# A change to a kernel

A Trainium2 kernel in Tile. Each change is traced through the code before it is run; then its result is given, and at the end why.

## The inputs

From the reference program:

~~~python
D_MODEL = 1024
BATCH = 1
SEQ = 512
DEPTH = 2
N_META = 16
BLOCK = 128
META_PAD = BLOCK - N_META
RMS_EPS = 1e-6
NEG_INF = -1e30
LRU_WIDTH = D_MODEL // 2
LRU_HEADS = 8
LRU_BLOCK_W = LRU_WIDTH // LRU_HEADS
CONV_W = 4
LRU_C = 8.0
ATT_HEADS = 8
ATT_KV_HEADS = 2
ATT_HEAD_DIM = 64
WINDOW = 128
ROPE_THETA = 500000.0
ROT_DIM = ATT_HEAD_DIM // 4
Q_WIDTH = ATT_HEADS * ATT_HEAD_DIM
KV_WIDTH = ATT_KV_HEADS * ATT_HEAD_DIM
AB_IN_WIDTH = 2 * LRU_WIDTH + Q_WIDTH + 2 * KV_WIDTH
AB_OUT_WIDTH = LRU_WIDTH + Q_WIDTH
SPLIT_AB = (LRU_WIDTH, 2 * LRU_WIDTH, 2 * LRU_WIDTH + Q_WIDTH, 2 * LRU_WIDTH + Q_WIDTH + KV_WIDTH)
RET_HEADS = 4
RET_QK_DIM = D_MODEL // RET_HEADS
RET_V_DIM = 2 * D_MODEL // RET_HEADS
RET_THETA = 10000.0
RET_IN_WIDTH = 6 * D_MODEL
SPLIT_RET = (D_MODEL, 2 * D_MODEL, 4 * D_MODEL)
D_FF = -(-8 * D_MODEL // (3 * 256)) * 256
F32 = jnp.float32
N_MIXERS = 2
N_A_LAYERS = (DEPTH + 1) // 2
N_B_LAYERS = DEPTH // 2
GDN_HEADS = 8
GDN_DK = 128
def setup_inputs(seed=0):
    out = dict(first_inputs(seed))
    for name, value in second_inputs(seed + 1).items():
        if name != "x":
            out[name + "_2"] = value
    return out
def setup_inputs(seed=0):
    import zlib
    import numpy as np
    out = dict(_drawn_inputs(seed))
    spreads = {}
    factors = {'mix_norm_ab': 3.649,
     'lru_b_a': 8.0,
     'lru_b_i': 8.0,
     'q_norm': 8.0,
     'k_norm': 8.0,
     'attn_sinks': 64.0,
     'norm_mix_2': 5.546,
     'norm_ffn_2': 4.189,
     'gdn_out_norm_2': 7.702,
     'dsw_q_norm_2': 23.528,
     'dsw_k_norm_2': 8.0,
     'mix_norm_ret': 3.031,
     'ffn_norm': 3.259,
     'rel_bias_2': 5.294}
    for name, (base, spread) in spreads.items():
        noise = np.random.default_rng([zlib.crc32(name.encode()), seed]).standard_normal(out[name].shape)
        drawn = base * np.exp(spread * noise) if base else spread * noise
        out[name] = __import__('jax').numpy.asarray(drawn.astype(out[name].dtype))
    for name, factor in factors.items():
        out[name] = (out[name] * factor).astype(out[name].dtype)
    return out
~~~

## The kernel

This version passes the check below. Parts that the changes do not touch are left out, as marked.

~~~python
import math
from contextlib import ExitStack, contextmanager
import numpy as np
import concourse.bass as bass
import concourse.tile as tile
from concourse import mybir
from concourse._compat import with_exitstack
F32 = mybir.dt.float32
F32R = mybir.dt.float32r
AF = mybir.ActivationFunctionType
OP = mybir.AluOpType
AX = mybir.AxisListType
PSUM = bass.MemoryType.PSUM
D = 1024
KD = D // 128
S = 512
NM = 16
T = S + NM
HT = T // 2
NFF = 22
EPS = 1e-6
NEG = -1e30
# ... lines 23 to 28 stand in the diff
    for name, n in parts:
        VEC[name] = at
        at += n
    VEC["n"] = at
_layout_vec([
    ("gain_ab", 8), ("gain_f0", 8), ("gain_ret", 8), ("gain_f1", 8),
# ... lines 35 to 37 left out
    ("gconv", 96), ("gout", 1), ("b_ada", 96), ("dq", 1), ("dk", 1)
])
class Net:
    def __init__(self, ctx, tc, A):
        self.tc, self.nc, self.A = tc, tc.nc, A
# ... lines 43 to 72 stand in the diff
    def split(self, hi, lo, src):
        self.nc.scalar.activation(hi, src, AF.Copy)
        self.nc.vector.tensor_sub(lo, src, hi.bitcast(F32))
    def _split_tile(self, s):
        if s not in self.wsplit:
            src = self.wp.tile([128, 1024], F32, name="wraw", tag="wraw", bufs=3)
            self.nc.sync.dma_start(src, self.A["wstream"][s])
            hi = self.wp.tile([128, 1024], F32R, name="whi", tag="whi", bufs=4)
            lo = self.wp.tile([128, 1024], F32R, name="wlo", tag="wlo", bufs=4)
            self.nc.scalar.activation(hi, src, AF.Copy)
            self.lo_eng.tensor_tensor(lo, src, hi.bitcast(F32), op=OP.subtract)
            self.wsplit[s] = (hi, lo)
            self.wsplit.pop(s - 8, None)
        return self.wsplit[s]
    def blocks(self, n):
        out = []
        for i in range(self.wpos, self.wpos + n):
            hi, lo = self._split_tile(i // 8)
            c = (i % 8) * 128
            out.append((hi[:, c:c + 128], lo[:, c:c + 128]))
        self.wpos += n
        return out
    def mm3(self, ps, wb, acts, start=True, stop=True):
        n = len(wb)
        mm = self.nc.tensor.matmul
        for k in range(n):
            (wh, wl), (ah, al) = wb[k], acts[k]
# ... lines 100 to 113 stand in the diff
            wbs = [self.blocks(nk) for _ in group]
            pss = [self.psum() for _ in group] if shared else None
            for (t0, n) in tk:
                for gi, g in enumerate(group):
                    ps = pss[gi][:, t0:t0 + n] if shared else self.psum()[:, :n]
                    self.mm3(ps, wbs[gi], acts(t0, n))
                    if not (whole and shared):
                        evict(g, t0, n, ps)
                    elif (t0, n) == tk[-1]:
                        evict(g, 0, t0 + n, pss[gi][:, :t0 + n])
            m += len(group)
    def sq_add(self, acc, m, lo, n, first):
        nc = self.nc
        x = self.X[:, m, lo:lo + n]
        if first:
            nc.scalar.activation(acc[:, lo:lo + n], x, AF.Square)
        else:
            sq = self.tmp()
            nc.scalar.activation(sq[:, :n], x, AF.Square)
            nc.vector.tensor_add(acc[:, lo:lo + n], acc[:, lo:lo + n], sq[:, :n])
    def rstd(self, sq, n, groups, mul, add):
        nc, G = self.nc, groups
        at = list(range(0, n - 127, 128)) + ([n - 128] if n % 128 else [])
        m = len(at) * G
# ... lines 138 to 144 stand in the diff
            wide = self.tp.tile([128, 640], F32, name="wide", tag="wide" + self.cur, bufs=2)[:, :m * 64]
            nc.vector.tensor_copy(wide.rearrange("p (g c) -> p g c", c=64), col[:, :m, None].to_broadcast([128, m, 64]))
        out = []
        for i, t in enumerate(at):
            src = col[:, i:i + 1].to_broadcast([128, 128]) if G == 1 else wide[:, i * 128:i * 128 + 128]
            o = t
            if t + 128 > 512:
                ps, o = self.aux(), 0
                out.append((512, n - 512, ps[:, 512 - t:n - t]))
            nc.tensor.transpose(ps[:, o:o + 128], src, self.ident)
            if not out:
                out.append((0, min(n, 512), ps[:, :min(n, 512)]))
        return out
    def normed(self, acc, hs, gain, t0, n, xo, shift=None):
        nc = self.nc
        rows = acc if isinstance(acc, list) else [(t0, n, self.rstd(acc[:, xo + t0:xo + t0 + n], n, 1, 1.0 / D, EPS)[0][2])]
        for k in range(KD):
            hi, lo = hs[k]
            t = self.tmp()
            for r0, rn, row in rows:
                a, b = max(r0, t0), min(r0 + rn, t0 + n)
                if a < b:
                    nc.vector.scalar_tensor_tensor(t[:, a - t0:b - t0], self.X[:, k, xo + a:xo + b], gain[:, k:k + 1],
                                                   row[:, a - r0:b - r0], op0=OP.mult, op1=OP.mult)
            if shift is None:
                self.split(hi[:, t0:t0 + n], lo[:, t0:t0 + n], t[:, :n])
            else:
                sh = shift[:, k:k + 1]
                nc.scalar.activation(hi[:, t0:t0 + n], t[:, :n], AF.Identity, bias=sh)
                nc.vector.scalar_tensor_tensor(lo[:, t0:t0 + n], t[:, :n], sh, hi[:, t0:t0 + n].bitcast(F32),
                                               op0=OP.add, op1=OP.subtract)
    def act_tile(self):
        return (self.ap.tile([128, self.wact], F32R, name="ahi", tag="ahi", bufs=self.nact),
                self.ap.tile([128, self.wact], F32R, name="alo", tag="alo", bufs=self.nact))
# ... lines 179 to 193 left out
        nc.vector.tensor_mul(a, a, c)
        nc.vector.tensor_scalar(b, z, -1.0 if negate else 1.0, 0.0, op0=OP.mult, op1=OP.max)
        nc.vector.scalar_tensor_tensor(out, a, 2.0, b, op0=OP.mult, op1=OP.add)
def load_consts(N):
# ... lines 198 to 205 stand in the diff
    nc.vector.memset(one, 1.0)
    halves = N.const.tile([128, 2], F32, name="halves")
    nc.vector.memset(halves, 0.0)
    nc.vector.memset(halves[:64, 0:1], 1.0)
    nc.vector.memset(halves[64:, 1:2], 1.0)
    N.part = {1: one, 2: halves}
    N.mhalf = N.const.tile([128, 10], F32, name="mhalf")
    nc.vector.memset(N.mhalf, -0.5)
    N.mods = [N.const.tile([128, 48], F32, name=f"mod{i}") for i in range(2)]
    N.acc = N.const.tile([128, T], F32, name="acc")
def sl(tiles):
    return lambda t0, n: [(a[:, t0:t0 + n], b[:, t0:t0 + n]) for a, b in tiles]
def ffn(N, hs, T_, xo, gate_col, last=False, bg=None):
    nc = N.nc
    half = NFF // 2
    toks = H528 if T_ == T else FULL
    stt = H528 if T_ == T else H512
    for ph in range(2):
        hid = []
        gates = {}
        def evict_up(m, t0, n, ps):
            j = m // 2
            if m % 2 == 0:
                gates[j, t0] = sg = N.tmp()
                nc.scalar.activation(sg[:, :n], ps, AF.Silu)
                return
            if len(hid) <= j:
                hid.append(N.act_tile())
                if bg is not None:
                    bg.step(2 if j % 2 else 3)
            hi, lo = hid[j]
            sg = gates.pop((j, t0))
            nc.vector.tensor_mul(sg[:, :n], sg[:, :n], ps)
# ... lines 239 to 245 stand in the diff
        nc = N.nc
        self.c = pool.tile([128, D], F32, name="cond")
        nc.gpsimd.dma_start(self.c, N.A["c"].to_broadcast([128, D]))
        nc.scalar.activation(self.c, self.c, AF.Silu)
        self.mod = N.mods[layer]
    def step(self, n):
        N, nc = self.N, self.N.nc
        if self.at == 48:
            return
        for m in range(self.at, min(self.at + n, 48)):
            r = self.pool.tile([128, D], F32, name="araw", bufs=4)
            nc.gpsimd.dma_start(r, N.A["w_ada"][self.layer, m])
            nc.vector.scalar_tensor_tensor(r, r, 1.0, self.c, op0=OP.mult, op1=OP.mult, accum_out=self.mod[:, m:m + 1])
        self.at = min(self.at + n, 48)
        if self.at == 48:
            nc.vector.tensor_add(self.mod, self.mod, N.vec("b_ada", 48 * self.layer, 48))
            for i, name in ((8, f"mix{self.layer}"), (32, f"ffn{self.layer}")):
                sc = self.mod[:, i:i + 8]
                nc.vector.scalar_tensor_tensor(sc, sc, 1.0, N.vec(name, 0, 8), op0=OP.add, op1=OP.mult)
def residual(N, m, t0, n, ps, xo, gate_col, final):
    nc = N.nc
    x = N.X[:, m, xo + t0:xo + t0 + n]
# ... lines 268 to 270 left out
        nc.vector.scalar_tensor_tensor(x, ps, gate_col[:, m:m + 1], x, op0=OP.mult, op1=OP.add)
    if final:
        N.sq_add(N.acc, m, xo + t0, n, m == 0)
def layer_ab(N, ctx):
# ... lines 275 to 287 stand in the diff
    nc.gpsimd.dma_start(mask, A["c_swa"])
    mm16 = pl.tile([16, 16], F32, name="mm16")
    nc.gpsimd.dma_start(mm16, A["c_swa_meta"])
    sinks = pl.tile([128, 8], F32, name="sinks")
    nc.gpsimd.dma_start(sinks, A["sinks"].to_broadcast([128, 8]))
    wa = pl.tile([128, 4, 128], F32, name="wa")
    nc.gpsimd.dma_start(wa, A["lru_wa"])
    wi = pl.tile([128, 4, 128], F32, name="wi")
# ... lines 296 to 302 stand in the diff
            nc.scalar.activation(qkv[:, m, t0:t0 + n], ps, AF.Copy)
        elif m < 10:
            nc.scalar.activation(xp[:, m - 6, 3 + t0:3 + t0 + n], ps, AF.Copy)
        else:
            nc.scalar.activation(gt[:, m - 10, t0:t0 + n], ps, AF.Copy)
    shuf = [(i + 8) % 16 if i < 16 else i for i in range(32)]
    vt = pl.tile([128, 5, 128], F32, name="vt")
    def normed_rotary(q, g):
        sq = N.tmp()
        nc.scalar.activation(sq, q, AF.Square)
        for t0, n, rs in N.rstd(sq, T, 2, 1.0 / 64, EPS):
# ... lines 314 to 325 left out
        nc.vector.tensor_copy(vt[:16, 0], pv[:16, :128])
    def prepare(m):
        with N.strand("b"):
            if m == 1:
# ... lines 330 to 336 stand in the diff
        k = qkv[:, 0]
        def meta():
            sm = pl.tile([16, 8, 16], F32, name="sm")
            for kv in range(2):
# ... lines 341 to 347 left out
            nc.vector.reduce_max(mst[:, 0], sm, AX.X)
# ... lines 349 to 353 left out
            nc.vector.reduce_sum(mst[:, 2], sm, AX.X)
# ... lines 355 to 366 left out
            pr = ps[:, :64].rearrange("p (j q) -> p j q", j=4)
            N.split(yah[:, :, 0:16], yal[:, :, 0:16], pr)
        def scores(b, kv):
            q0 = 16 + b * 128
            nk = 144 if b == 0 else 272
            r = kv * 64
            s = wk.tile([128, 4, 272], F32, name="s", bufs=3)
            for j in range(4):
                ps = N.aux()
                if b > 1:
                    nc.tensor.matmul(ps[:, 0:16], qkv[r:r + 64, 2 + j, q0:q0 + 128], k[r:r + 64, 0:16], start=True, stop=True)
                    nc.tensor.matmul(ps[:, 16:nk], qkv[r:r + 64, 2 + j, q0:q0 + 128], k[r:r + 64, q0 - 128:q0 + 128],
                                     start=True, stop=True)
                else:
                    nc.tensor.matmul(ps[:, :nk], qkv[r:r + 64, 2 + j, q0:q0 + 128], k[r:r + 64, 0:nk], start=True, stop=True)
# ... lines 382 to 387 left out
            st = wk.tile([128, 5, 4], F32, name="st")
            sk = sinks[:, kv * 4:kv * 4 + 4]
            nc.vector.reduce_max(st[:, 0], s[:, :, :nk], AX.X)
            nc.vector.tensor_max(st[:, 0], st[:, 0], sk)
            nc.vector.tensor_scalar(st[:, 1], st[:, 0], -1.0, None, op0=OP.mult)
            for j in range(4):
                nc.scalar.activation(s[:, j, :nk], s[:, j, :nk], AF.Exp, bias=st[:, 1, j:j + 1],
                                     accum_out=st[:, 2, j:j + 1])
            nc.vector.tensor_sub(st[:, 3], sk, st[:, 0])
            nc.scalar.activation(st[:, 3], st[:, 3], AF.Exp)
            nc.vector.tensor_add(st[:, 3], st[:, 3], st[:, 2])
            nc.vector.reciprocal(st[:, 4], st[:, 3])
            for j in range(4):
                nc.vector.tensor_scalar(s[:, j, :nk], s[:, j, :nk], st[:, 4, j:j + 1], None, op0=OP.mult)
            return s
        def values(b, kv, s, po):
            q0 = 16 + b * 128
            nk = 144 if b == 0 else 272
            r = kv * 64
            segs = [(0, 16, 0)] + ([(16, 128, b)] if b else []) + [(nk - 128, 128, b + 1)]
            for i, (c, w, blk) in enumerate(segs):
# ... lines 409 to 411 left out
                p = wk.tile([128, 512], F32, name="pt", bufs=3)
                nc.scalar.activation(p[:w], pt[:w], AF.Copy)
                nc.tensor.matmul(po[r:r + 64], vt[:w, blk, r:r + 64], p[:w], start=i == 0, stop=i == len(segs) - 1)
            if kv == 1:
                N.split(yah[:, :, q0:q0 + 128], yal[:, :, q0:q0 + 128], po.rearrange("p (j q) -> p j q", j=4))
        ahead = []
        for i in range(10):
            if i < 8:
                ahead.append((i // 2, i % 2, scores(i // 2, i % 2)))
            if i >= 2:
                cur = ahead.pop(0)
                if cur[1] == 0:
                    po = N.aux()
# ... lines 425 to 431 stand in the diff
    N.softplus(nsp, N.vec("lam", 0, 4), pl, [128, 4], negate=True)
    nc.vector.tensor_scalar(nsp, nsp, -8.0, None, op0=OP.mult)
    def lru_gates():
        for i in range(4):
            c = xc[:, i]
            nc.vector.tensor_scalar(c, xp[:, i, 0:T], N.vec("conv_w", 4 * i), N.vec("conv_b", i), op0=OP.mult, op1=OP.add)
            for j in range(1, 4):
                nc.vector.scalar_tensor_tensor(c, xp[:, i, j:j + T], N.vec("conv_w", 4 * i + j), c,
                                               op0=OP.mult, op1=OP.add)
            for w, bias, dst in ((wa, "b_a", r), (wi, "b_i", gi)):
                for t0, n in H528:
                    ps = N.aux()
                    nc.tensor.matmul(ps[:, :n], w[:, i], c[:, t0:t0 + n], start=True, stop=True)
                    nc.scalar.activation(dst[:, i, t0:t0 + n], ps[:, :n], AF.Identity, bias=N.vec(bias, i))
    def lru():
        nc.scalar.activation(r, r, AF.Sigmoid)
        nc.scalar.activation(gi, gi, AF.Sigmoid)
        nc.gpsimd.tensor_tensor(xc, xc, gi, op=OP.mult)
        for i in range(4):
            t, u = gi[:, i], N.tmp()
# ... lines 452 to 454 left out
            nc.vector.scalar_tensor_tensor(t, u, 1.0, t, op0=OP.add, op1=OP.mult)
        nc.scalar.activation(gi, gi, AF.Sqrt, scale=-1.0)
        nc.vector.memset(gi[:, :, 0:1], 1.0)
        for i in range(4):
# ... lines 459 to 465 stand in the diff
            nc.vector.tensor_mul(t, t, gt[:, i])
            N.split(yr[i][0], yr[i][1], t)
    def project(first, n, **kw):
        N.units(n, KD, H528, lambda m, *a: evict(first + m, *a), sl(hs), **kw)
    project(0, 2, stage=2)
# ... lines 471 to 473 left out
    with N.strand("c"):
        lru_gates()
        lru()
    for m in range(2, 6):
        project(m, 1)
# ... lines 479 to 497 stand in the diff
    nc.scalar.dma_start(dec, A["c_decay"])
    h_all = lambda t0, n: [(a[:, t0:t0 + n], b[:, t0:t0 + n]) for a, b in hs]
    h_own = lambda t0, n: [(a[:, NM + t0:NM + t0 + n], b[:, NM + t0:NM + t0 + n]) for a, b in hs]
    ys = []
    def rotary(dst, half, ps, t0, c, n):
# ... lines 503 to 506 left out
        else:
            t, u = N.tmp()[:, :n], N.tmp()[:, :n]
# ... lines 509 to 512 left out
    def project(h):
# ... lines 514 to 518 left out
        N.units(2, KD, H528, lambda m, t0, n, ps: rotary(k, m, ps, t0, t0, n), h_all, stage=2 if h == 0 else 0)
        N.units(2, KD, FULL, lambda m, t0, n, ps: rotary(q, m, ps, t0, NM + t0, n), h_own)
        def evict_v(m, t0, n, ps):
            if t0 == 0:
                evict_v.raw = N.tmp()
# ... lines 524 to 529 left out
            for b in range(4):
                nc.tensor.transpose(pt[:, b * 128:b * 128 + 128], r[:, NM + b * 128:NM + b * 128 + 128], N.ident)
# ... lines 532 to 535 left out
        N.units(4, KD, H528, evict_v, h_all)
        N.units(4, KD, FULL, lambda m, t0, n, ps: nc.scalar.activation(sg[:, m], ps, AF.Silu), h_own)
        return q, k, v, vm, sg
    def attend(h, q, k, v, vm, sg):
        keys = [(k[:, :, 0:16], vm, 16, 0, dec[:16, h, 16:T])]
        for c in range(4):
            keys.append((k[:, :, NM + 128 * c:NM + 128 * c + 128], v[:, c], 128, 128 * c, dec[:, h, 0:S - 128 * c]))
        pts = []
        for i, (kk, _, w, c0, d) in enumerate(keys):
# ... lines 545 to 550 left out
            pts.append(p)
        ssq = N.tmp()
        for j in range(4):
            po = N.aux()
            for i, (_, vv, w, c0, _) in enumerate(keys):
# ... lines 556 to 559 left out
            else:
                sq = N.tmp()
                nc.scalar.activation(sq[:, :S], po, AF.Square)
                nc.vector.tensor_add(ssq[:, :S], ssq[:, :S], sq[:, :S])
        rs = N.rstd(ssq[:, :S], S, 1, 1.0 / 512, EPS)[0][2]
        for j in range(4):
            y = N.tmp()
            nc.vector.tensor_mul(y[:, :S], sg[:, j], rs)
            hi, lo = N.act_tile()
            N.split(hi[:, :S], lo[:, :S], y[:, :S])
            ys.append((hi, lo))
# ... lines 571 to 577 stand in the diff
    p1 = project(1)
    with N.strand("b"):
        attend(1, *p1)
    p2 = project(2)
    with N.strand("b"):
# ... lines 583 to 585 left out
    with N.strand("b"):
        attend(3, *p3)
    out(1)
    out(2)
    out(3, True)
def layer_gdn(N, ctx):
    nc, A, tc = N.nc, N.A, N.tc
# ... lines 593 to 603 stand in the diff
    gmask = pl.tile([128, 3, 128], F32, name="gmask")
    nc.scalar.dma_start(gmask, A["c_gmask"])
    odd = pl.tile([128, 2], F32, name="odd")
    nc.scalar.dma_start(odd, A["c_odd"])
    gate = pl.tile([128, 2, 8], F32, name="gate")
    nc.scalar.dma_start(gate.rearrange("p a h -> p (a h)"), A["gdn_gate"].to_broadcast([128, 16]))
# ... lines 610 to 612 left out
    def gates():
        wab = pl.tile([128, KD, 16], F32, name="wab", tag="w2")
        nc.scalar.dma_start(wab, A["gdn_ab"])
        wabh = pl.tile([128, KD, 16], F32R, name="wabh", tag="w3")
        wabl = pl.tile([128, KD, 16], F32R, name="wabl", tag="w1")
        N.split(wabh, wabl, wab)
# ... lines 619 to 626 left out
        tm = pl.tile([128, 4, 4, 8], F32, name="gtm", tag="w2")
# ... lines 628 to 646 left out
        rows = pl.tile([64, 128], F32, name="rows", tag="y", bufs=2)
        nc.scalar.activation(rows, pt[:64, :128], AF.Copy)
        nc.gpsimd.dma_start(drows, rows)
    def conv_silu(ps, ch, dst):
        w = lambda j: N.vec("gconv", 4 * ch + j)
        raw = N.tmp()[:, :S]
# ... lines 653 to 657 left out
    def unit_norm(x, scale):
        sq = N.tmp()
        nc.scalar.activation(sq[:, :S], x, AF.Square)
        nc.vector.tensor_mul(x, x, N.rstd(sq[:, :S], S, 1, scale, scale * EPS)[0][2])
    def group(gi):
        h0 = 4 * gi
        st = {}
        def big(name, tag=None, bufs=1):
            return pl.tile([128, 4, S], F32, name=name, tag=tag or name, bufs=bufs)
        def proj_k():
            st["k"] = k = big("k", bufs=2)
# ... lines 669 to 671 left out
            N.units(4, KD, FULL, ev, h_all, stage=2 if gi == 0 else 0, stage_toks=H512, whole=True)
        def proj_q():
            st["q"] = q = big("q", bufs=2)
# ... lines 675 to 677 left out
            N.units(4, KD, FULL, ev, h_all)
        def proj_v():
            st["vb"] = vb = big("vb")
            def ev(j, t0, n, ps):
                t = N.tmp()
                conv_silu(ps, 16 + h0 + j, t[:, :S])
                token_major(vb[:, j], t[:, :S], cols[:, 1, :, h0 + j])
            N.units(4, KD, FULL, ev, h_all)
        def proj_z():
            st["z"] = z = big("z", "k", 2) if gi == 0 else big("z", "LT")
            N.units(4, KD, FULL, lambda j, t0, n, ps: nc.scalar.activation(z[:, j], ps, AF.Silu), h_all)
        def token_major(dst, src, col):
# ... lines 690 to 692 left out
            nc.vector.tensor_mul(dst.rearrange("p (c d) -> p c d", c=4), pt.rearrange("p (c d) -> p c d", c=4),
                                 col[:, :, None].to_broadcast([128, 4, 128]))
        def decay(j):
            h = h0 + j
            row = pl.tile([128, S], F32, name="grow", tag="w2")
            chunks = lambda t: t.rearrange("p (c t) -> p c t", c=4)
            rows = drows.rearrange("(q c h) t -> q h c t", q=2, h=8)
            nc.gpsimd.dma_start(chunks(row), rows[0, h:h + 1].to_broadcast([128, 4, 128]))
# ... lines 701 to 706 left out
            nc.gpsimd.dma_start(chunks(b), rows[1, h:h + 1].to_broadcast([128, 4, 128]))
# ... lines 708 to 710 left out
        def scores():
            st["aT"] = aT = big("aT") if gi else N.X[:, 0:4, NM:T]
            st["LT"] = LT = big("LT")
            q, k = st["q"], st["k"]
            for j in range(4):
                dd, eg = decay(j)
                for half in range(2):
# ... lines 718 to 724 left out
                    pr = ps.rearrange("p (c two i) -> p c two i", c=2, two=2)
                    sl = slice(half * 256, half * 256 + 256)
                    nc.vector.tensor_mul(aT[:, j, sl].rearrange("p (c i) -> p c i", c=2), pr[:, :, 0],
                                         dd[:, 2 * half:2 * half + 2, 0])
                    nc.vector.tensor_mul(LT[:, j, sl].rearrange("p (c i) -> p c i", c=2), pr[:, :, 1],
# ... lines 730 to 732 left out
        def solve():
            by_chunk = lambda t: t.rearrange("p h (c i) -> p h c i", c=4)
            st["LTc"], st["X"] = LT, X = by_chunk(st["LT"]), by_chunk(big("Xf"))
            st["XT"] = big("XT") if gi else N.X[:, 4:8, NM:T]
            st["XTc"] = by_chunk(st["XT"])
# ... lines 738 to 744 stand in the diff
                nc.vector.transpose(Ls[s], LTm[s, :, s].rearrange("p a (r i) -> p i r a", r=2))
            nc.vector.tensor_scalar(L16, Ls[:, :, 0:16], odd[:, 0:1], None, op0=OP.mult)
            nc.vector.scalar_tensor_tensor(L16, Ls[:, :, 16:32], odd[:, 1:2], L16, op0=OP.mult, op1=OP.add)
# ... lines 748 to 754 stand in the diff
                nc.vector.tensor_reduce(Xs[:, :n, i], pr[:, :n, :n], AX.X, OP.add, negate=True)
            Xw = pl.tile([128, 16, 32], F32, name="Xw", tag="w1")
            for r in range(2):
                nc.vector.tensor_scalar(Xw[:, :, 16 * r:16 * r + 16], Xs, odd[:, r:r + 1], None, op0=OP.mult)
# ... lines 759 to 761 left out
        def inverse(c):
            LT, X, XT = st["LTc"][:, :, c], st["X"][:, :, c], st["XTc"][:, :, c]
            at = lambda h: slice(h * 128, h * 128 + 128)
            pt = N.aux()
            for h in range(4):
                nc.tensor.transpose(pt[:, at(h)], X[:, h], N.ident)
            nc.scalar.activation(XT, quads(pt), AF.Copy)
            for level in range(2):
                lm = pl.tile([128, 4, 128], F32, name="lm", tag="lm")
                nc.gpsimd.tensor_tensor(lm, LT, gmask[:, None, level].to_broadcast([128, 4, 128]), op=OP.mult)
                py, y = N.aux(), pl.tile([128, 4, 128], F32, name="y", tag="y", bufs=2)
                for h in range(4):
                    nc.tensor.matmul(py[:, at(h)], lm[:, h], X[:, h], start=True, stop=True)
# ... lines 775 to 780 left out
                nc.vector.tensor_sub(X, X, quads(p1))
# ... lines 782 to 784 left out
            y = pl.tile([128, 4, 64], F32, name="y2", tag="y", bufs=2)
            for h in range(4):
                nc.tensor.matmul(py[d, h * 64:h * 64 + 64], LT[u, h, d], X[u, h, u], start=True, stop=True)
# ... lines 788 to 792 left out
        def scan(c):
            q, k, vb, aT, XT = (st[n] for n in ("q", "k", "vb", "aT", "XT"))
            state = st.get("state")
            sl = slice(c * 128, c * 128 + 128)
            at = lambda h: slice(h * 128, h * 128 + 128)
            if c < 3:
                p = N.aux()
                for h in range(4):
                    nc.tensor.transpose(p[:, at(h)], k[:, h, sl], N.ident)
                kd = pl.tile([128, 4, 128], F32, name="kd")
                nc.vector.tensor_mul(kd, quads(p), cols[:, 2, c, h0:h0 + 4, None].to_broadcast([128, 4, 128]))
            if c:
                p = N.aux()
                for h in range(4):
                    nc.tensor.matmul(p[:, at(h)], k[:, h, sl], state[:, h], start=True, stop=True)
                r = pl.tile([128, 4, 128], F32, name="r")
                for h in range(4):
                    nc.vector.scalar_tensor_tensor(r[:, h], p[:, at(h)], cols[:, 3, c, h0 + h:h0 + h + 1], vb[:, h, sl],
                                                   op0=OP.mult, op1=OP.add)
            p = N.aux()
            for h in range(4):
                nc.tensor.matmul(p[:, at(h)], XT[:, h, sl], r[:, h] if c else vb[:, h, sl], start=True, stop=True)
            vn = pl.tile([128, 4, 128], F32, name="vn")
            nc.scalar.activation(vn, quads(p), AF.Copy)
            if c < 3:
# ... lines 818 to 820 left out
                st["state"] = new = pl.tile([128, 4, 128], F32, name="state", bufs=2)
# ... lines 822 to 828 left out
            for h in range(4):
                if c:
                    nc.tensor.matmul(p[:, at(h)], state[:, h], q[:, h, sl], start=True, stop=False)
                nc.tensor.matmul(p[:, at(h)], vn[:, h], aT[:, h, sl], start=not c, stop=True)
            nc.scalar.activation(q[:, :, sl], quads(p), AF.Copy)
        def finish(c):
            o, z = (st[n][:, :, c * 128:c * 128 + 128] for n in ("q", "z"))
            sq = N.tmp()[:, :S]
            nc.scalar.activation(quads(sq), o, AF.Square)
            rs = N.rstd(sq, S, 1, 1.0 / 128, EPS)[0][2]
            y = quads(N.tmp()[:, :S])
            nc.vector.scalar_tensor_tensor(y, o, N.vec("gout"), quads(rs), op0=OP.mult, op1=OP.mult)
            if gi == 0:
# ... lines 842 to 851 stand in the diff
    xd = dram.tile([128, KD, S], F32, name="xd")
    nc.sync.dma_start(xd, N.X[:, :, NM:T])
    out = lambda m, t0, n, ps, final: residual(N, m, t0, n, ps, NM, mod[:, 16:24], final)
    k0()
# ... lines 856 to 865 left out
    nc.sync.dma_start(N.X[:, :, NM:T], xd)
    k1()
    q1()
    run("c", scores1)
    run("c", solve1)
    run("c", inverse1, 0)
    z0()
    for c in range(4):
# ... lines 874 to 898 stand in the diff
    ys = []
    def by_class(ap):
        return ap.rearrange("p (r u) -> p u r", r=4)
    def natural(ap):
        return ap.rearrange("p (u r) -> p u r", r=4)
    def project(hp):
        tb = pl.tile([128, 2, 640], F32, name="tb")
        nc.gpsimd.dma_start(tb, A["dsw_bias"][hp])
        nc.gpsimd.tensor_tensor(tb, tb, mask[:, None, :].to_broadcast([128, 2, 640]), op=OP.add)
        q = pl.tile([128, 3, S], F32, name="dq", bufs=2)
        k = pl.tile([128, 3, S], F32, name="dk", bufs=2)
        v = pl.tile([128, 3, 4, 128], F32, name="dv", bufs=2)
        def ev_qk(m, t0, n, ps):
            g = m // 2
            dst, gain = (q, "dq") if m % 2 == 0 else (k, "dk")
            raw, sq = N.tmp(), N.tmp()
            nc.scalar.activation(raw[:, :n], ps, AF.Copy)
            nc.scalar.activation(sq[:, :n], ps, AF.Square)
            rs = N.rstd(sq[:, :n], n, 2, 1.0 / 64, EPS)[0][2]
            if g == 0:
                nc.vector.scalar_tensor_tensor(dst[:, g, t0:t0 + n], raw[:, :n], N.vec(gain), rs,
                                               op0=OP.mult, op1=OP.mult)
            else:
                u0, un = t0 // 4, n // 4
                nc.vector.scalar_tensor_tensor(by_class(dst[:, g])[:, u0:u0 + un], natural(raw[:, :n]), N.vec(gain),
                                               natural(rs), op0=OP.mult, op1=OP.mult)
        N.units(6, KD, FULL, ev_qk, h_all, stage=2 if hp == 0 else 0, stage_toks=H512)
        def put_v(g, t0, n, src):
            raw = N.tmp()[:, :S]
# ... lines 928 to 932 left out
        N.units(3, KD, FULL, put_v, h_all)
        return tb, q, k, v
    def attend(tb, q, k, v):
        s0 = pl.tile([128, 2, 896], F32, name="s0")
        s12 = pl.tile([128, 2, 2, 4, 128], F32, name="s12")
        for a in range(2):
# ... lines 939 to 950 left out
            for g in (1, 2):
                ps = N.aux()
                for c in range(4):
                    sl = slice(c * 128, c * 128 + 128)
                    nc.tensor.matmul(ps[:, sl], q[r, g, sl], k[r, g, sl], start=True, stop=True)
# ... lines 956 to 959 left out
        st0 = pl.tile([128, 2, 4, 2], F32, name="st0")
# ... lines 961 to 963 left out
        nc.vector.reduce_max(st0[:, 0, 0], s0[:, :, 0:128], AX.X)
        for a in range(2):
            nc.vector.reduce_max(st0[:, 0, 1:4, a], s0[:, a, 128:896].rearrange("p (b k) -> p b k", b=3), AX.X)
# ... lines 967 to 988 left out
        nc.vector.tensor_copy(c0.rearrange("p b s a -> p s b a"), st0)
# ... lines 990 to 1013 left out
        for a in range(2):
# ... lines 1015 to 1020 left out
            def transposed(parts):
# ... lines 1022 to 1024 left out
                p = pl.tile([128, 512], F32, name="dpt", bufs=3)
# ... lines 1026 to 1028 left out
            po = transposed([s0[:, a, sl.stop - 128:sl.stop] for sl in sl0])
            pv = transposed([s0[:, a, sl.start:sl.start + 128] for sl in sl0[1:]])
# ... lines 1031 to 1044 left out
        t = N.tmp()[:, :S]
        nc.scalar.activation(t, p0, AF.Copy)
        nc.vector.tensor_add(natural(t), natural(t), by_class(p12))
        hi, lo = N.act_tile()
        N.split(hi, lo, t)
        ys.append((hi, lo))
    for hp in range(4):
        cur = project(hp)
        with N.strand("b"):
# ... lines 1054 to 1060 stand in the diff
    N.out = out
    nc = tc.nc
    load_consts(N)
    def dump():
# ... lines 1065 to 1104 stand in the diff
        nc.sync.dma_start(out[:, m:m + 2], N.X[:, m:m + 2, NM:T])
def _blocks(w):
    k, m = w.shape
    return w.reshape(k // 128, 128, m // 128, 128).transpose(2, 0, 1, 3)
def _ffn_blocks(gu, dn):
# ... lines 1110 to 1112 left out
    for ph in range(2):
        for j in range(ph * half, (ph + 1) * half):
            out += [g[j], g[NFF + j]]
        for m in range(KD):
            out.append(d[m, ph * half:(ph + 1) * half])
# ... lines 1118 to 1120 left out
def _arrays(inp):
    a = {n: np.ascontiguousarray(v) for n, v in inp.items()}
# ... lines 1123 to 1127 left out
    w.append(_blocks(a["ab_w_in"][0][:, order]))
    rows = np.concatenate([np.arange(512), 512 + qcols])
    wo = _blocks(a["ab_w_out"][0][rows])
# ... lines 1131 to 1141 left out
    x0 = np.concatenate([a["meta_tokens"], a["x"][0]]).T.reshape(KD, 128, T).transpose(1, 0, 2)
# ... lines 1143 to 1145 left out
    parts = {
        "gain_ab": _cols(a["mix_norm_ab"][0]), "gain_f0": _cols(a["ffn_norm"][0]),
# ... lines 1148 to 1158 left out
    names = sorted((n for n in VEC if n != "n"), key=VEC.get)
# ... lines 1160 to 1189 left out
    for hp in range(4):
# ... lines 1191 to 1244 left out
~~~

## The check

Each version is built for the chip and then run in the instruction-level simulator with its race detector on. The run must end, and the outputs must be finite and agree with the reference within bounds. A version can fail by a data race, a semaphore race, a deadlock, NaN or inf, wrong values, a read of memory that it has not written, or a refusal by the build. The simulator fills memory that was never written with NaN and refuses most reads of bytes that still belong to an earlier tile. Tile gives a tile its slot at its first write; tiles of one tag take their slots in the order in which the code first writes them, while other ready work may be reordered; a deadlock over slots is found when the kernel is built.

## Change 1, to the kernel above

~~~diff
--- before.py
+++ after.py
@@ -23,6 +23,7 @@
 H528 = [(0, HT), (HT, HT)]
 FULL = [(0, S)]
 H512 = [(0, 256), (256, 256)]
+FFN_BANKS = {"mm": [0, 1, 2, 3, 4, 5], "a": [6, 7], "n": [6, 7]}
 VEC = {}
 def _layout_vec(parts):
     at = 0
@@ -43,30 +44,39 @@
         nc = self.nc
         self.const = ctx.enter_context(tc.tile_pool(name="const", bufs=1))
         self.wp = ctx.enter_context(tc.tile_pool(name="wp", bufs=1))
+        self.hp = ctx.enter_context(tc.tile_pool(name="head", bufs=1))
+        self.pp = ctx.enter_context(tc.tile_pool(name="psum", bufs=1, space=PSUM))
         self.cur = "a"
         self.X = self.const.tile([128, KD, T], F32, name="X")
         self.wpos = 0
         self.wsplit = {}
     @contextmanager
-    def layer(self, name, acts, width, mm, aux, tmp, rcol=4, pool_split=False):
+    def layer(self, name, acts, width, banks, tmp, pool_split=False):
         with ExitStack() as c:
             self.ap = c.enter_context(self.tc.tile_pool(name="act" + name, bufs=1))
             self.tp = c.enter_context(self.tc.tile_pool(name="tmp" + name, bufs=1))
-            self.pp = c.enter_context(self.tc.tile_pool(name="psum" + name, bufs=1, space=PSUM))
             self.lo_eng = self.nc.gpsimd if pool_split else self.nc.vector
-            self.nact, self.wact, self.nmm, self.naux, self.ntmp, self.nrcol = acts, width, mm, aux, tmp, rcol
+            self.nact, self.wact, self.banks, self.ntmp = acts, width, {k: list(b) for k, b in banks.items()}, tmp
             yield c
     @contextmanager
     def strand(self, name):
         old, self.cur = self.cur, name
         yield
         self.cur = old
+    def bank(self, strand):
+        b = self.banks[strand]
+        b.append(b.pop(0))
+        return self.pp.tile([128, 512], F32, name="mm" if strand == "mm" else "aux", tag=f"bank{b[-1]}")
     def psum(self):
-        return self.pp.tile([128, 512], F32, name="mm", tag="mm", bufs=self.nmm)
+        return self.bank("mm")
     def aux(self):
-        return self.pp.tile([128, 512], F32, name="aux", tag="aux" + self.cur, bufs=self.naux[self.cur])
+        return self.bank(self.cur)
     def tmp(self):
+        if self.cur == "n" or self.ntmp[self.cur] == "n":
+            return self.hp.tile([128, T], F32, name="t", tag="tn", bufs=3)[:, :self.wact]
         return self.tp.tile([128, self.wact], F32, name="t", tag="t" + self.cur, bufs=self.ntmp[self.cur])
+    def head(self):
+        return tuple(self.hp.tile([128, T], F32R, name=n, tag=n, bufs=KD)[:, :self.wact] for n in ("hhi", "hlo"))
     def vec(self, name, i=0, n=1):
         c = VEC[name] + i
         return self.vecs[:, c:c + n]
@@ -100,14 +110,14 @@
             mm(ps, wh, ah, start=start and k == 0, stop=False)
             mm(ps, wh, al, start=False, stop=False)
             mm(ps, wl, ah, start=False, stop=stop and k == n - 1)
-    def units(self, tiles, nk, toks, evict, acts, stage=0, stage_toks=None, stage_last=False, whole=False):
+    def units(self, tiles, nk, toks, evict, acts, stage=0, stage_toks=None, stage_last=0, whole=False):
         st = stage_toks or toks
         m = 0
         while m < tiles:
             if m == 0 and stage:
                 group, tk = list(range(min(stage, tiles))), st
-            elif m == tiles - 1 and stage_last:
-                group, tk = [m], st
+            elif stage_last and m == tiles - stage_last:
+                group, tk = list(range(m, tiles)), st
             else:
                 group, tk = [m], toks
             shared = tk is not toks and tk[-1][0] + tk[-1][1] <= 512
@@ -138,7 +148,7 @@
         ps = self.aux()
         for i, t in enumerate(at):
             nc.tensor.matmul(ps[:, i * G:i * G + G], sq[:, t:t + 128], self.part[G], start=True, stop=True)
-        col = self.tp.tile([128, 10], F32, name="rcol", tag="rcol" + self.cur, bufs=self.nrcol)
+        col = self.hp.tile([128, 10], F32, name="rcol", tag="rcol" + self.cur, bufs=4)
         nc.vector.tensor_scalar(col[:, :m], ps[:, :m], mul, add, op0=OP.mult, op1=OP.add)
         nc.gpsimd.tensor_tensor(col[:, :m], col[:, :m], self.mhalf[:, :m], op=OP.pow)
         if G == 2:
@@ -198,8 +208,9 @@
     nc, A = N.nc, N.A
     N.vecs = N.const.tile([128, VEC["n"]], F32, name="vecs")
     nc.scalar.dma_start(N.vecs, A["vecs"])
-    for k in range(KD):
-        (nc.sync if k % 2 else nc.scalar).dma_start(N.X[:, k], A["x0"][:, k])
+    for t0, n in H528:
+        for k in range(0, KD, 2):
+            (nc.sync if k % 4 else nc.scalar).dma_start(N.X[:, k:k + 2, t0:t0 + n], A["x0"][:, k:k + 2, t0:t0 + n])
     N.ident = N.const.tile([128, 128], F32, name="ident")
     nc.gpsimd.dma_start(N.ident, A["c_ident"])
     one = N.const.tile([128, 1], F32, name="one")
@@ -239,7 +250,7 @@
             N.split(hi[:, t0:t0 + n], lo[:, t0:t0 + n], sg[:, :n])
         N.units(2 * half, KD, toks, evict_up, sl(hs), stage=(2 if T_ == T else 4) if ph == 0 else 0, stage_toks=stt)
         N.units(KD, half, toks, lambda m, t0, n, ps: residual(N, m, t0, n, ps, xo, gate_col, ph == 1 and not last),
-                sl(hid), stage_toks=stt, stage_last=ph == 1 and not last)
+                sl(hid), stage_toks=stt, stage_last=2 if ph == 1 and not last else 0)
 class Ada:
     def __init__(self, N, pool, layer):
         self.N, self.pool, self.layer, self.at = N, pool, layer, 0
@@ -275,13 +286,12 @@
     nc, A = N.nc, N.A
     pl = ctx.enter_context(N.tc.tile_pool(name="ab", bufs=1))
     wk = ctx.enter_context(N.tc.tile_pool(name="abw", bufs=2))
-    hs = [N.act_tile() for _ in range(KD)]
-    with N.strand("b"):
-        for k in range(KD):
-            N.sq_add(N.acc, k, 0, T, k == 0)
-        rows = N.rstd(N.acc, T, 1, 1.0 / D, EPS)
+    hs = [N.head() for _ in range(KD)]
+    with N.strand("n"):
         for t0, n in H528:
-            N.normed(rows, hs, N.vec("gain_ab", 0, 8), t0, n, 0)
+            for k in range(KD):
+                N.sq_add(N.acc, k, t0, n, k == 0)
+            N.normed(N.acc, hs, N.vec("gain_ab", 0, 8), t0, n, 0)
     rope = pl.tile([128, 2, T], F32, name="rope")
     nc.gpsimd.dma_start(rope, A["c_rope"])
     mask = pl.tile([128, 272], F32, name="mask")
@@ -296,7 +306,6 @@
     nc.gpsimd.dma_start(wi, A["lru_wi"])
     qkv = pl.tile([128, 6, T], F32, name="qkv")
     xp = pl.tile([128, 4, T + 3], F32, name="xp")
-    gt = pl.tile([128, 4, T], F32, name="gt")
     nc.vector.memset(xp[:, :, 0:3], 0.0)
     def evict(m, t0, n, ps):
         if m < 6:
@@ -330,7 +339,6 @@
                 values_by_token(qkv[:, 1])
             else:
                 normed_rotary(qkv[:, m], N.vec("q_norm") if m else N.vec("k_norm"))
-    yr = [N.act_tile() for _ in range(4)]
     yah = pl.tile([128, 4, T], F32R, name="yah")
     yal = pl.tile([128, 4, T], F32R, name="yal")
     def attention():
@@ -425,7 +433,7 @@
                 values(*cur, po)
             if i == 3:
                 meta()
-    xc = pl.tile([128, 4, T], F32, name="xc")
+    xc = pl.tile([128, 4, T], F32, name="xc", tag="xc")
     gi = pl.tile([128, 4, T], F32, name="gi")
     r = xp[:, :, 0:T]
     nsp = pl.tile([128, 4], F32, name="nsp")
@@ -459,7 +467,9 @@
             g = xc[:, i]
             nc.vector.tensor_mul(g, g, gi[:, i])
             nc.vector.tensor_tensor_scan(gi[:, i], r[:, i], g, 0.0, op0=OP.mult, op1=OP.add)
+    yr = []
     def lru_out():
+        yr.extend(N.head() for _ in range(4))
         nc.scalar.activation(gt, gt, AF.Gelu_apprx_tanh)
         for i in range(4):
             t = gi[:, i]
@@ -479,19 +489,20 @@
         prepare(m)
     with N.strand("b"):
         attention()
+    gt = pl.tile([128, 4, T], F32, name="gt", tag="xc")
     project(10, 4)
     with N.strand("c"):
         lru_out()
     N.units(KD, 4, H528, lambda m, t0, n, ps: residual(N, m, t0, n, ps, 0, None, False), sl(yr))
     N.units(KD, 4, H528, lambda m, t0, n, ps: residual(N, m, t0, n, ps, 0, None, True),
-            sl([(yah[:, j], yal[:, j]) for j in range(4)]))
+            sl([(yah[:, j], yal[:, j]) for j in range(4)]), stage_toks=H528, stage_last=2)
 def layer_ret(N, ctx):
     nc, A = N.nc, N.A
     pl = ctx.enter_context(N.tc.tile_pool(name="ret", bufs=1))
     rope = pl.tile([128, 2, T], F32, name="rrope")
     nc.scalar.dma_start(rope, A["c_rrope"])
-    hs = [N.act_tile() for _ in range(KD)]
-    with N.strand("b"):
+    hs = [N.head() for _ in range(KD)]
+    with N.strand("n"):
         for t0, n in H528:
             N.normed(N.acc, hs, N.vec("gain_ret", 0, 8), t0, n, 0)
     dec = pl.tile([128, 4, T], F32, name="dec")
@@ -571,7 +582,7 @@
     def out(h, last=False):
         acts = lambda t0, n: [(a[:, t0:t0 + n], b[:, t0:t0 + n]) for a, b in ys[4 * h:4 * h + 4]]
         N.units(KD, 4, FULL, lambda m, t0, n, ps: residual(N, m, t0, n, ps, NM, None, last), acts,
-                stage_toks=H512, stage_last=last)
+                stage_toks=H512, stage_last=2 if last else 0)
     p0 = project(0)
     with N.strand("b"):
         attend(0, *p0)
@@ -593,11 +604,10 @@
     pl = ctx.enter_context(tc.tile_pool(name="gdn", bufs=1))
     dram = ctx.enter_context(tc.tile_pool(name="gdr", bufs=1, space=bass.MemoryType.DRAM))
     mod = N.mods[0]
-    halves = lambda: [N.ap.tile([128, KD, S], F32R, name=n, tag=n) for n in ("hi", "lo")]
-    hhi, hlo = halves()
-    hs = [(hhi[:, k], hlo[:, k]) for k in range(KD)]
-    for t0, n in H512:
-        N.normed(N.acc, hs, mod[:, 8:16], t0, n, NM, shift=mod[:, 0:8])
+    hs = [N.head() for _ in range(KD)]
+    with N.strand("n"):
+        for t0, n in H512:
+            N.normed(N.acc, hs, mod[:, 8:16], t0, n, NM, shift=mod[:, 0:8])
     h_all = lambda t0, n: [(a[:, t0:t0 + n], b[:, t0:t0 + n]) for a, b in hs]
     causal = pl.tile([128, 128], F32, name="causal")
     nc.scalar.dma_start(causal, A["c_causal"])
@@ -738,7 +748,8 @@
             nc.gpsimd.memset(X, 0.0)
             LTm, Xm = (t.rearrange("p h c i -> p (h c) i") for t in (LT, X))
             Ls = pl.tile([128, 16, 32], F32, name="Ls", tag="w1")
-            L16 = pl.tile([128, 16, 16], F32, name="L16", tag="w2")
+            work = pl.tile([128, 2, 16, 16], F32, name="L16", tag="w2")
+            L16, pr = work[:, 0], work[:, 1]
             Xs = pl.tile([128, 16, 16], F32, name="Xs", tag="w3")
             for qd in range(4):
                 s = slice(32 * qd, 32 * qd + 32)
@@ -748,7 +759,6 @@
             nc.vector.memset(L16.rearrange("p i j -> p (i j)")[:, 0:256:17], 1.0)
             nc.vector.memset(Xs, 0.0)
             nc.vector.memset(Xs.rearrange("p i j -> p (i j)")[:, 0:256:17], -1.0)
-            pr = pl.tile([128, 16, 16], F32, name="pr")
             for i in range(16):
                 n = i + 1
                 nc.vector.tensor_mul(pr[:, :n, :n], Xs[:, :n, :n], L16[:, i:n, :n].to_broadcast([128, n, n]))
@@ -842,10 +852,12 @@
                 nc.vector.tensor_mul(o, y, z)
             else:
                 nc.vector.tensor_mul(y, y, z)
-                N.split(yhi[:, 4:8, c * 128:c * 128 + 128], ylo[:, 4:8, c * 128:c * 128 + 128], y)
+                if c == 0:
+                    st["y"] = [pl.tile([128, 4, S], F32R, name=n, tag=tag, bufs=2) for n, tag in (("yhi", "q"), ("ylo", "k"))]
+                N.split(*(t[:, :, c * 128:c * 128 + 128] for t in st["y"]), y)
         return proj_k, proj_q, proj_v, proj_z, scores, solve, inverse, scan, finish, st
     k0, q0, v0, z0, scores0, solve0, inverse0, scan0, finish0, st0 = group(0)
-    k1, q1, v1, z1, scores1, solve1, inverse1, scan1, finish1, _ = group(1)
+    k1, q1, v1, z1, scores1, solve1, inverse1, scan1, finish1, st1 = group(1)
     def run(strand, step, *args):
         with N.strand(strand):
             step(*args)
@@ -874,25 +886,26 @@
         run("b", finish0, c)
     v1()
     z1()
-    yhi, ylo = halves()
+    ys = [N.head() for _ in range(4)]
     for h in range(4):
-        N.split(yhi[:, h], ylo[:, h], st0["q"][:, h])
-    ys = lambda h, t0, n: [(yhi[:, i, t0:t0 + n], ylo[:, i, t0:t0 + n]) for i in range(h, h + 4)]
-    N.units(KD, 4, FULL, lambda *a: out(*a, False), lambda *a: ys(0, *a))
+        N.split(*ys[h], st0["q"][:, h])
+    N.units(KD, 4, FULL, lambda *a: out(*a, False), sl(ys))
     for c in range(4):
         run("b", scan1, c)
         if c < 3:
             run("c", inverse1, c + 1)
         run("b", finish1, c)
-    N.units(KD, 4, FULL, lambda *a: out(*a, True), lambda *a: ys(4, *a), stage_toks=H512, stage_last=True)
+    N.units(KD, 4, FULL, lambda *a: out(*a, True), sl([(st1["y"][0][:, h], st1["y"][1][:, h]) for h in range(4)]),
+            stage_toks=H512, stage_last=2)
 def layer_dsw(N, ctx):
     nc, A, tc = N.nc, N.A, N.tc
     pl = ctx.enter_context(tc.tile_pool(name="dsw", bufs=1))
     dram = ctx.enter_context(tc.tile_pool(name="dsr", bufs=2, space=bass.MemoryType.DRAM))
     mod = N.mods[1]
-    hs = [N.act_tile() for _ in range(KD)]
-    for t0, n in H512:
-        N.normed(N.acc, hs, mod[:, 8:16], t0, n, NM, shift=mod[:, 0:8])
+    hs = [N.head() for _ in range(KD)]
+    with N.strand("n"):
+        for t0, n in H512:
+            N.normed(N.acc, hs, mod[:, 8:16], t0, n, NM, shift=mod[:, 0:8])
     h_all = lambda t0, n: [(a[:, t0:t0 + n], b[:, t0:t0 + n]) for a, b in hs]
     mask = pl.tile([128, 640], F32, name="dmask")
     nc.scalar.dma_start(mask, A["c_dsw"])
@@ -1054,7 +1067,7 @@
             attend(*cur)
     out = lambda m, t0, n, ps, final: residual(N, m, t0, n, ps, NM, mod[:, 16:24], final)
     N.units(KD, 3, FULL, lambda *a: out(*a, False), sl(ys[:3]))
-    N.units(KD, 1, FULL, lambda *a: out(*a, True), sl(ys[3:]), stage_toks=H512, stage_last=True)
+    N.units(KD, 1, FULL, lambda *a: out(*a, True), sl(ys[3:]), stage_toks=H512, stage_last=2)
 @with_exitstack
 def tile_kernel(ctx: ExitStack, tc: tile.TileContext, A: dict, out: bass.AP, upto: int = 99):
     N = Net(ctx, tc, A)
@@ -1065,40 +1078,42 @@
         nc.sync.dma_start(out, N.X[:, :, NM:T])
     def feed(T_, xo, gain, shift=None, **kw):
         halves = H528 if T_ == T else H512
-        hs = [N.act_tile() for _ in range(KD)]
-        for t0, n in halves:
-            N.normed(N.acc, hs, gain, t0, n, xo, shift=shift)
+        hs = [N.head() for _ in range(KD)]
+        with N.strand("n"):
+            for t0, n in halves:
+                N.normed(N.acc, hs, gain, t0, n, xo, shift=shift)
         ffn(N, hs, T_, xo, **kw)
-    with N.layer("0", 8, T, 2, {"a": 0, "b": 4, "c": 2}, {"a": 2, "b": 2, "c": 1}) as c:
+    with N.layer("0", 0, T, {"mm": [0, 1], "b": [2, 3, 4, 5], "c": [6, 7], "n": [6, 7]}, {"a": 1, "b": 2, "c": 1}) as c:
         layer_ab(N, c)
     if upto == 1:
         return dump()
-    with N.layer("1", 21, T, 6, {"a": 2}, {"a": 5}):
+    with N.layer("1", 13, T, FFN_BANKS, {"a": 4}):
         feed(T, 0, N.vec("gain_f0", 0, 8), gate_col=None, bg=Ada(N, N.ap, 0))
     if upto == 2:
         return dump()
-    with N.layer("2", 16, T, 4, {"a": 1, "b": 3}, {"a": 4, "b": 4}) as c:
+    with N.layer("2", 8, T, {"mm": [0, 1, 2, 3], "a": [4], "b": [5, 6, 7], "n": [6, 7]}, {"a": 4, "b": 4}) as c:
         layer_ret(N, c)
     if upto == 3:
         return dump()
-    with N.layer("3", 21, S, 6, {"a": 2}, {"a": 5}):
+    with N.layer("3", 13, S, FFN_BANKS, {"a": 4}):
         feed(S, NM, N.vec("gain_f1", 0, 8), gate_col=None, bg=Ada(N, N.ap, 1))
     if upto == 4:
         return dump()
-    with N.layer("4", 8, S, 2, {"a": 2, "b": 2, "c": 2}, {"a": 3, "b": 2}, rcol=3, pool_split=True) as c:
+    with N.layer("4", 0, S, {"mm": [0, 1], "a": [6, 7], "b": [4, 5], "c": [2, 3], "n": [6, 7]}, {"a": "n", "b": 2},
+                 pool_split=True) as c:
         layer_gdn(N, c)
     if upto == 5:
         return dump()
-    with N.layer("5", 21, S, 6, {"a": 2}, {"a": 5}):
+    with N.layer("5", 13, S, FFN_BANKS, {"a": 4}):
         mod = N.mods[0]
         feed(S, NM, mod[:, 32:40], mod[:, 24:32], gate_col=mod[:, 40:48])
     if upto == 6:
         return dump()
-    with N.layer("6", 12, S, 3, {"a": 2, "b": 3}, {"a": 6, "b": 2}) as c:
+    with N.layer("6", 4, S, {"mm": [0, 1, 2], "a": [6, 7], "b": [3, 4, 5], "n": [6, 7]}, {"a": 6, "b": 2}) as c:
         layer_dsw(N, c)
     if upto == 7:
         return dump()
-    with N.layer("7", 21, S, 6, {"a": 2}, {"a": 5}):
+    with N.layer("7", 13, S, FFN_BANKS, {"a": 4}):
         mod = N.mods[1]
         feed(S, NM, mod[:, 32:40], mod[:, 24:32], gate_col=mod[:, 40:48], last=True)
     for m in range(0, KD, 2):
~~~

### Trace

1. The diff, hunk by hunk.
   - `FFN_BANKS`: lists of PSUM bank numbers.
   - `Net`/`layer`: one pool `head` and one PSUM pool `psum`, both `bufs=1`. `bank()` rotates a list and takes tag `bank{b}`. `tmp()` may use tag `tn` (3 slots). `head()` gives `hhi`/`hlo` (8 slots each).
   - `units`: `stage_last` becomes a count.
   - `rstd`: `rcol` moves to `hp`, 4 slots per strand.
   - `load_consts`: X is loaded in eight pieces, by token half and tile pair.
   - `ffn`, `layer_ret`, `layer_gdn`, `layer_dsw`: `stage_last=2`, `head()` inputs, strand `n` for the norms.
   - `layer_ab`: norm per half, `gt` on tag `xc`, `yr` from `head()`.
   - gdn: `pr` joins `L16` in tag `w2`; `yhi`/`ylo` use tags `q` and `k`.
   - `tile_kernel`: bank lists for all eight layers.

2. X load. `range(0, KD, 2)` gives k=0,2,4,6, so `k:k + 2` covers all eight tiles. H528 covers 0..264 and 264..528. Every byte of X is written once, and source and destination shapes agree. This closes.

3. Norm in `layer_ab`. For t0=0, n=264, `sq_add` writes acc[0:264] for k=0 and adds k=1..7. `rstd` then makes at=[0,128,136], m=3, and the transposes end at column 264 of a 512-column bank. The second half reads acc[264:528], written by its own `sq_add` calls. `sq[:, :n]` is taken from `tmp()`, which in strand `n` is the `tn` tile and needs no `ntmp` entry because `self.cur == "n"` is tested first. Closed.

4. `head()` slots in `layer_ab`. `hs` takes all eight `hhi` and `hlo` slots. `yr` asks for four more. Are the first four free in time? `yr.extend(...)` runs inside `lru_out()`, called after `project(10, 4)`, the last reader of `hs`. No `hs` read follows, so the releases do not depend on the `yr` writes. `gt` on tag `xc` is first written in `project(10, 4)`. The last use of `xc` is the scan inside `lru()`, which is traced earlier, and `lru_out` touches only `gi` and `gt`. Both close.

5. `units` with `stage_last=2`. At tiles=8 the last group is m=6,7. In gdn with H512 it is shared and takes two `mm` banks, with `"mm": [0, 1]`. Each is filled over both halves, and the evictions need only aux banks or `tmp`. For H528 in `layer_ab`, 528 exceeds 512, so `shared` is false and each (half, tile) takes its own bank and is evicted at once. `stage_toks=H528` is the same object as `toks`, which also makes `shared` false. Closed.

6. `bank()` rotation. Before, the aux tiles of strand b were one tag with 4 slots, so a new tile could take whichever slot was free. Now `b.append(b.pop(0))` picks one physical bank strictly in turn, and each tag `bank{n}` holds a single slot. Question: does any PSUM tile stay live while four more `aux()` calls are made in layer 0's strand b, whose list is `[2, 3, 4, 5]`?

7. The attention loop answers it. `scores` calls `ps = N.aux()` once per j, four times per call. At i=2:
   - `scores(1, 0)` makes four calls, a full turn.
   - `cur` = (0, 0), so `po = N.aux()`. Name its bank P and its call number 0.
   - `values(0, 0)` walks segs. With b=0, nk=144, they are (0,16,0) and (16,128,1), two segments. Each reads a `pt` that goes through `nc.scalar.activation(p[:w], pt[:w], AF.Copy)`. The line that makes `pt` (409 to 411) is left out. If it is one `N.aux()` per segment, the calls are 1 and 2.

   At i=3, `scores(1, 1)` makes calls 3, 4, 5, 6. Call 4 returns to bank P. But `po` is still unfinished: `values(0, 1)` comes after and writes `po[64:128]`, and `N.split(yah..., po.rearrange(...))` then reads it.

8. Can the scheduler get around call 4 by delaying that score? The scores of (1, 1) feed `values(1, 1)`, not `values(0, 1)`, so delaying them alone would not close a cycle. The `pt` tiles of `values(0, 1)` are calls 7 and 8. Call 7 lies in the bank of call 3, freed once that score is copied to `s`. Call 8 lies in bank P. Its transpose may be written only after `po` is released. The release of `po` needs `nc.tensor.matmul(po[r:r + 64], vt[:w, blk, r:r + 64], p[:w], ...)` for the second segment, and its `p` is copied from that very `pt`. The cycle is:
   - `pt` (call 8) waits for the slot of `po`.
   - `po` waits for its last matmul.
   - that matmul waits for `pt` (call 8).

   No reordering breaks it, since bank P has one slot and one tag.

9. How far does this lean on the hidden line? Even with no aux call for the `pt` tiles of `values(0, 0)`, the four calls of `scores(1, 1)` would reach bank P at call 4 while `po` is open. Its first write would then have to wait for `values(0, 1)`. A `pt` in PSUM drawn from strand b is the only fitting source in the printed code: `psum()` is the projection source, and `values` runs under `N.strand("b")`. In the old version four pooled slots let `po` keep one while three circulated, so that count does not conflict with this finding.

10. Later blocks i=4..9. `po` of block 1 opens at i=4. With b≥1 there are three segments, so two `values` calls make six `pt` tiles and the scores between them add four. Bank P comes round at least twice during the life of `po`. At i=8 and 9 the scores stop, yet three `pt` tiles, then the fourth, return to P before the last matmul. The same cycle repeats.

11. Layer 6 has `"b": [3, 4, 5]`. In `attend`, `p0` and `p12` are both read at the end, and `transposed` is called inside the loop over a. The lines that make them are left out. With three banks in strict turn, two long-lived tiles leave one, so the same pattern is likely, but the printed lines do not settle it. In `layer_ret`, `po` is made afresh per j after `pts` is complete, so it closes.

12. gdn. `work` [128,2,16,16] holds `L16` and `pr` as disjoint halves. `pr[:, :n, :n]` is written before its reduce. `st["y"]` is made at `c == 0` and read through `st1` after four finishes, so all columns are written. `tmp()` in strand c would miss its key, but the printed strand-c steps of this layer do not call it. The `act0` and `act4` pools hold no tiles; nothing printed reads them. The space total cannot be formed; eight `head` pairs replace eight `act` pairs of the same width at most.

13. Weighing. The data hunks close. The rotation in step 8 makes `po` and a `pt` that `po` needs share one single-slot tag, in the first layer and on every schedule. A slot cycle is found when the kernel is built, before any value is computed. The forecast is a deadlock, with the remaining doubt in the hidden `pt` line.

Verdict before the run: it deadlocks (chance of passing: 6 in 100).

### Result

The version deadlocked.

~~~text
DeadlockException: Deadlock detected!
Tile aux_1223 (needed by I-1224, InstMatmult from kernel.py::389) is waiting for a slot of tag 'bank2' of pool 'psum' (bufs=1); all of that tag's slots are held by aux_1202.
Tile s_1306 (needed by I-1310, InstTensorScalarPtr from kernel.py::395) is waiting for a slot of tag 's' (without tag= or offset=, a tile's tag is its name) of pool 'abw' (bufs=3); all of that tag's slots are held by s_1140, s_1173, s_1219.
Tile aux_1340 (needed by I-1341, InstMatmult from kernel.py::419) is waiting for a slot of tag 'bank4' of pool 'psum' (bufs=1); all of that tag's slots are held by aux_1311.
Tile aux_1348 (needed by I-1349, InstMatmult from kernel.py::419) is waiting for a slot of tag 'bank5' of pool 'psum' (bufs=1); all of that tag's slots are held by aux_1315.
Tile whi_2500 (needed by I-2502, InstActivation from kernel.py::92) is waiting for a slot of tag 'whi' (without tag= or offset=, a tile's tag is its name) of pool 'wp' (bufs=4); all of that tag's slots are held by whi_2095, whi_2165, whi_2239, whi_2313.
Tile wraw_2691 (needed by I-2692, InstDMACopy from kernel.py::89) is waiting for a slot of tag 'wraw' (without tag= or offset=, a tile's tag is its name) of pool 'wp' (bufs=3); all of that tag's slots are held by wraw_2498, wraw_2504, wraw_2631.
If the tiles on a line above must be live at the same time, raise bufs= for their tag or give some of them another tag.
  line 1255, in kernel: with _tile.TileContext(nc, schedule_with_timeline_sim=True) as tc:
~~~

## Trying a fix

Steps 6 to 8 found it: `aux_1202`, holder of `bank2`, is call 0's open `po`; `aux_1223`, wanted by `scores(1, 1)`, is call 4. The `bank4`, `bank5` and `s_1306` waits likely follow. `po` needs banks outside the turn; step 11's layer 6 likely repeats the slip.

~~~diff
--- before.py
+++ after.py
@@ -430,5 +430,5 @@
                 cur = ahead.pop(0)
                 if cur[1] == 0:
-                    po = N.aux()
+                    po = N.bank("o")
                 values(*cur, po)
             if i == 3:
@@ -1033,7 +1033,9 @@
                 nc.vector.tensor_mul(s12[:, a, g], s12[:, a, g], e12[:, g, :, a:a + 1].to_broadcast([128, 4, 128]))
             def transposed(parts):
+                old, N.cur = N.cur, "t"
                 pt = N.aux()
                 for i, s in enumerate(parts):
                     nc.tensor.transpose(pt[:, i * 128:i * 128 + 128], s, N.ident)
+                N.cur = old
                 p = pl.tile([128, 512], F32, name="dpt", bufs=3)
                 n = 128 * len(parts)
@@ -1084,5 +1086,6 @@
                 N.normed(N.acc, hs, gain, t0, n, xo, shift=shift)
         ffn(N, hs, T_, xo, **kw)
-    with N.layer("0", 0, T, {"mm": [0, 1], "b": [2, 3, 4, 5], "c": [6, 7], "n": [6, 7]}, {"a": 1, "b": 2, "c": 1}) as c:
+    with N.layer("0", 0, T, {"mm": [0, 1], "b": [2, 3, 4, 5], "c": [6, 7], "n": [6, 7], "o": [6, 7]},
+                 {"a": 1, "b": 2, "c": 1}) as c:
         layer_ab(N, c)
     if upto == 1:
@@ -1110,5 +1113,6 @@
     if upto == 6:
         return dump()
-    with N.layer("6", 4, S, {"mm": [0, 1, 2], "a": [6, 7], "b": [3, 4, 5], "n": [6, 7]}, {"a": 6, "b": 2}) as c:
+    with N.layer("6", 4, S, {"mm": [0, 1, 2], "a": [6, 7], "b": [3, 4, 5], "n": [6, 7], "t": [6, 7]},
+                 {"a": 6, "b": 2}) as c:
         layer_dsw(N, c)
     if upto == 7:
~~~

Layer 0's `po` moves to banks 6 and 7, whose gate tiles are traced earlier and never need `po`; banks 2 to 5 then carry only short-lived tiles in `scores` and `values`. Layer 6's transposes leave the banks that `p0` and `p12` likely hold. No new bank or SBUF space is used. The risk is hidden lines: `meta()`, the body of `transposed`, or another long-lived tile in a two-bank turn. Chance of passing: 69 in 100.

The patched version passed the check.

The pass confirms that `po` outside strand b's turn clears the build's cycle, so the patch cures the fault for the check; the patched version was not run on a chip. It keeps the change but makes `po` share banks 6 and 7 with the tiles of strands c and n, each list turning on its own. The body of `transposed` is only partly among the hidden lines: the patch prints it down to `n = 128 * len(parts)`, with one `pt = N.aux()` per call. Layer 6's edit still rests on a guess about `p0` and `p12`, whose lines are left out; no run tested it alone, so its need is not proven. There the moved tiles share banks with strand a.

## Why change 1 failed

The deciding rule comes from the message and the stated slot behaviour: a tag with one slot gives it to its tiles in code order, whether or not another bank is free. A later tile that an open accumulator needs is thus queued behind every earlier tile of that tag, even one it does not need.

Before the change, one tag with 4 slots, `"aux" + self.cur`, protected these lines: `po` held one and three circulated.

On a chip. The build stops while the instructions are being ordered, so no program exists and nothing reaches a chip.

The trace in hindsight. The forecast was right. Step 8 decided it with the cycle of call 8 and `po`, but set call 4 aside as closing no cycle alone; the message shows call 4 waiting, and call 8 is queued behind it on the same tag. Step 9's guess that the hidden `pt` lines use `aux()` is borne out by the `aux` tiles in the message.

Step 12 is false in "of the same width at most": `head()` allocates [128, T], 528 columns, where the replaced tiles in S-width layers had 512. Step 4 is false in "touches only `gi` and `gt`": `lru_out` also writes `yr` through `N.split(yr[i][0], yr[i][1], t)`, which leaves its closing on `xc` intact.

Step 11 rests on left-out lines for layer 6 and `layer_ret`. The patched version passed with `layer_ret` as it was, which bears out its closing there; layer 6 was patched in the same try, so its old bank turn was not tested.

To carry over. When a multi-slot PSUM tag is split into single-slot tags taken in fixed turn, count the allocations made between the opening of an accumulator and its last read. If the turn returns to its bank for a tile that is first written after the accumulator's first write and that the accumulator needs before its last read, directly or through other tiles that must be released first, the build deadlocks.
